# A change to a kernel

A Trainium2 kernel in raw Bass. Each change is traced through the code before it is run; then its result is given, and at the end why.

## The inputs

From the reference program:

~~~python
D_MODEL = 1024
BATCH = 1
SEQ = 512
DEPTH = 1
CHUNK = 64
N_META = 16
D_CONV = D_MODEL // 4
CONV_WIDTH = 31
N_Q_HEADS = 8
N_KV_HEADS = 2
HEAD_DIM = 64
D_ATTN = N_Q_HEADS * HEAD_DIM
D_KV = N_KV_HEADS * HEAD_DIM
WINDOW = 128
N_PREV_CHUNKS = WINDOW // CHUNK - 1
N_HGRN_HEADS = 4
HGRN_DIM = 64
D_HGRN = N_HGRN_HEADS * HGRN_DIM
D_MIX = D_CONV + D_ATTN + D_HGRN
IN_SPLITS = (2 * D_CONV, D_ATTN, D_KV, D_KV, D_HGRN, D_HGRN, D_HGRN, D_HGRN)
D_IN_PROJ = 2 * D_CONV + D_ATTN + 2 * D_KV + 4 * D_HGRN
N_GROUPS = 4
EXPERTS_PER_GROUP = 8
N_EXPERTS = N_GROUPS * EXPERTS_PER_GROUP
TOP_K = 2
D_EXPERT = D_MODEL // 4
EPS = 1e-6
kernel_name = "hymba_chunked_conv_swa_hgrn2_hmoe"
_drawn_inputs = setup_inputs
def setup_inputs(seed: int = 0) -> dict:
    key = jax.random.key(seed)
    ks = jax.random.split(key, 24)
    def n(k, shape, scale):
        return scale * jax.random.normal(k, shape, jnp.float32)
    return {
        "x": n(ks[0], (BATCH, SEQ, D_MODEL), 1.0),
        "meta_tokens": n(ks[1], (N_META, D_MODEL), 1.0),
        "mix_norm": 1.0 + n(ks[2], (DEPTH, D_MODEL), 0.02),
        "w_in": n(ks[3], (DEPTH, D_MODEL, D_IN_PROJ), D_MODEL ** -0.5),
        "conv_dw_w": n(ks[4], (DEPTH, CONV_WIDTH, D_CONV), CONV_WIDTH ** -0.5),
        "conv_dw_b": n(ks[5], (DEPTH, D_CONV), 0.02),
        "conv_ln_g": 1.0 + n(ks[6], (DEPTH, D_CONV), 0.02),
        "conv_ln_b": n(ks[7], (DEPTH, D_CONV), 0.02),
        "attn_sinks": n(ks[8], (DEPTH, N_Q_HEADS), 0.5),
        "hgrn_lb_logits": n(ks[9], (DEPTH, D_HGRN), 0.5),
        "hgrn_norm_g": 1.0 + n(ks[10], (DEPTH, D_HGRN), 0.02),
        "w_out": n(ks[11], (DEPTH, D_MIX, D_MODEL), D_MIX ** -0.5),
        "ffn_norm": 1.0 + n(ks[12], (DEPTH, D_MODEL), 0.02),
        "w_router_group": n(ks[13], (DEPTH, D_MODEL, N_GROUPS), D_MODEL ** -0.5),
        "b_router_group": n(ks[14], (DEPTH, N_GROUPS), 0.01),
        "w_router_expert": n(ks[15], (DEPTH, D_MODEL, N_EXPERTS), D_MODEL ** -0.5),
        "b_router_expert": n(ks[16], (DEPTH, N_EXPERTS), 0.01),
        "w_exp_gate": n(ks[17], (DEPTH, N_EXPERTS, D_MODEL, D_EXPERT), D_MODEL ** -0.5),
        "w_exp_up": n(ks[18], (DEPTH, N_EXPERTS, D_MODEL, D_EXPERT), D_MODEL ** -0.5),
        "w_exp_down": n(ks[19], (DEPTH, N_EXPERTS, D_EXPERT, D_MODEL), D_EXPERT ** -0.5),
        "final_norm": 1.0 + n(ks[20], (D_MODEL,), 0.02),
    }
def setup_inputs(seed=0):
    import zlib
    import numpy as np
    out = dict(_drawn_inputs(seed))
    spreads = {}
    factors = {'conv_ln_g': 9.369,
     'conv_ln_b': 3.949,
     'attn_sinks': 15.319,
     'hgrn_norm_g': 11.845,
     'b_router_group': 11.442,
     'b_router_expert': 12.745,
     'final_norm': 8.67,
     'ffn_norm': 2.673}
    for name, (base, spread) in spreads.items():
        noise = np.random.default_rng([zlib.crc32(name.encode()), seed]).standard_normal(out[name].shape)
        drawn = base * np.exp(spread * noise) if base else spread * noise
        out[name] = __import__('jax').numpy.asarray(drawn.astype(out[name].dtype))
    for name, factor in factors.items():
        out[name] = (out[name] * factor).astype(out[name].dtype)
    return out
~~~

## The kernel

This version passes the check below. Parts that the changes do not touch are left out, as marked.

~~~python
import numpy as np
import concourse.bass as bass
from concourse import mybir
from collections import namedtuple
from contextlib import ExitStack
F32 = mybir.dt.float32
I32 = mybir.dt.int32
U32 = mybir.dt.uint32
ALU = mybir.AluOpType
ACT = mybir.ActivationFunctionType
AX = mybir.AxisListType.X
P = 128
D = 1024
KT = D // P
SEQ = 512
NT = SEQ // P
META = 16
# ... lines 18 to 20 left out
HD = 64
NQ, NKV = 8, 2
NE, NG, EPG = 32, 4, 8
# ... lines 24 to 40 left out
ET = NT - 1
# ... lines 42 to 103 left out
K_ID = 0
# ... lines 105 to 111 left out
K_MASK = K_RESET + SEQ
# ... lines 113 to 119 left out
K_DEAD = K_MASK
# ... lines 121 to 125 left out
EDGE = META + 2 * P
# ... lines 127 to 161 left out
def trunk(nc, x, w_in, attn_sinks, w_out, ffn_norm, w_router_group, b_router_group, w_router_expert,
          b_router_expert, final_norm, w_exp, turned, params, table, normed, expert_out, resid, out):
    ctx = ExitStack()
    with ctx:
        def sb(name, shape, dt=F32, of=ctx):
            return of.enter_context(nc.sbuf_tensor(name, shape, dt))
        def sem(name):
            return ctx.enter_context(nc.semaphore(name))
        bank_pair = [ctx.enter_context(nc.psum_tensor(f"bank_pair{i}", [P, 1024], F32)) for i in range(4)]
        bank = [bank_pair[i // 2][:, i % 2 * 512:(i % 2 + 1) * 512] for i in range(8)]
# ... lines 172 to 174 left out
        cst = sb("cst", [P, K_ALL])
# ... lines 176 to 179 left out
        gathered = sb("gathered", [P, D])[:, :]
# ... lines 181 to 183 left out
        area_m = sb("area_m", [P, KT * SEQ])
        area_g = sb("area_g", [P, KT * D_IN])
        at = [0]
        def cut(area, n, shape=None):
            a = area[:, at[0]:at[0] + n]
            at[0] += n
            return a
# ... lines 191 to 193 left out
        xr = [kept[:, j * D:(j + 1) * D] for j in range(NT - 1)] + [xs[:, NT - 1, :]]
        hT = area_h[:, :].rearrange("p (k t) -> p k t", k=KT)
        mixT = area_m[:, :].rearrange("p (k t) -> p k t", k=KT)
        TT = META + SEQ
        raw = area_x[:, :].rearrange("p (k t) -> p k t", k=KT)
        warm = area_m[:, 0:3 * P]
        root = area_m[:, 2 * SEQ + 2 * TT:2 * SEQ + 3 * TT]
# ... lines 201 to 209 left out
        early_sums = area_g[:, at[0]:at[0] + 3 * PARTS]
        late_from = at[0] + 3 * PARTS
# ... lines 212 to 220 left out
        assert at[0] >= late_from
# ... lines 222 to 225 left out
        at[0] = KT * D_IN - (4 * SEQ + 2 * NT * KW + NT * P + P + KT)
        assert at[0] >= 7 * PIECE
# ... lines 228 to 233 left out
        vp = cut(area_g, NT * P).rearrange("p (j e) -> p j e", j=NT)
        vm = cut(area_g, P)
# ... lines 236 to 243 stand in the diff
        hgrn_cols = [w_in_sb[:, k, C_HQ:C_HQ + 1024] for k in range(3, 7)]
        k2 = hgrn_cols[0].rearrange("p (c i e) -> p c i e", c=NC_, i=2)
# ... lines 246 to 249 left out
        at[0] = 7 * KT * DE
# ... lines 251 to 257 left out
        assert at[0] <= KT * D_IN
        sig = area_m[:, 2 * SEQ:2 * SEQ + 2 * TT].rearrange("p (c t) -> p c t", c=2)
        ed = [area_m[:, 2 * SEQ:4 * SEQ].rearrange("p (c t) -> p c t", c=2),
              area_m[:, 4 * SEQ:6 * SEQ].rearrange("p (c t) -> p c t", c=2)]
# ... lines 262 to 270 left out
        ident = cst[:, K_ID:K_ID + P]
        eps = cst[:, K_EPS:K_EPS + 1]
        one = cst[:, K_ONE:K_ONE + 1]
        ss, rstd = stat[:, 0:5], stat[:, 5:10]
        d_cst, d_rest, d_par, d_sink = sem("d_cst"), sem("d_rest"), sem("d_par"), sem("d_sink")
        d_x = [sem(f"d_x{j}") for j in range(NT)]
        d_win = [sem(f"d_win{i}") for i in range(7)]
# ... lines 278 to 285 stand in the diff
        b_ready = sem("b_ready"); lev_d = sem("lev_d"); lev_e = sem("lev_e"); lev_w = sem("lev_w")
        kb_ready = sem("kb_ready"); kbT = sem("kbT"); k2_a = sem("k2_a")
        u_done = sem("u_done"); state_done = sem("state_done"); g_done = sem("g_done"); g_used = sem("g_used")
        o_done = sem("o_done"); o_taken = sem("o_taken"); osq_done = sem("osq_done"); ms_done = sem("ms_done"); orstd = sem("orstd"); y_h = sem("y_h")
        conv_done = sem("conv_done"); conv_means = sem("conv_means"); cen_done = sem("cen_done")
        conv_factor = sem("conv_factor"); cnorm = sem("cnorm"); y_c = sem("y_c")
        s_done = sem("s_done"); s_ready = sem("s_ready"); p_exp = sem("p_exp"); p_ready = sem("p_ready")
        pT = sem("pT"); pa_ready = sem("pa_ready"); pb_ready = sem("pb_ready"); pv = sem("pv"); y_a = sem("y_a")
        sums_ready = sem("sums_ready"); part_made = sem("part_made")
        first_copied = sem("first_copied"); parts_added = sem("parts_added"); first_out = sem("first_out")
# ... lines 296 to 302 left out
        xf = area_h[:, 0:NT * D].rearrange("p (j d) -> p j d", j=NT)
        xg = [xf[:, 2, :], gathered]
        x_picked = xg[0]
        assert PIECE == 2 * D and XS == 2
        xT = [area_m[:, i * KT * P:(i + 1) * KT * P].rearrange("p (k c) -> p k c", k=KT) for i in range(2)]
        yb = [area_m[:, 2 * KT * P + i * D:2 * KT * P + (i + 1) * D] for i in range(2)]
        sg, ab, aT = (cst[:, K_MEAN + i * P:K_MEAN + (i + 1) * P] for i in range(3))
        ye = [a[:, 0:NT * D].rearrange("p (j d) -> p j d", j=NT) for a in (slot_of[5], slot_of[4])]
        at[0] = 0
        NR = NG + NE
        late = area_m[:, 3 * D:4 * D]
# ... lines 314 to 318 left out
        assert at[0] <= D and 2 * NT * P == D
        early_slot = area_m[:, 0:2 * ET * ROWS_A].rearrange("p (i c) -> p i c", i=2 * ET)
        assert 2 * ET * ROWS_A <= ET * P
        at[0] = SEQ
        early_val, early_of = (cut(area_m, 2 * ET * SLOTS).rearrange("p (k j n) -> p k j n", k=2, j=ET) for _ in range(2))
        at[0] = 0
# ... lines 325 to 327 left out
        at[0] = 10
        gm, m1, m2, gsum, wd = (cut(stat, NT) for _ in range(5))
        gexp = cut(stat, NT * NG).rearrange("p (j n) -> p j n", j=NT)
        at[0] = K_DEAD + KT * NR + 4 * P
        logit = cut(cst, NT * NR).rearrange("p (j n) -> p j n", j=NT)
        t4, oh4 = (cut(cst, NT * NG).rearrange("p (j n) -> p j n", j=NT) for _ in range(2))
# ... lines 334 to 336 left out
        assert at[0] <= K_IOTA
        rank, sum3, sum3_late = ev, t32[:, 0, :], t32[:, 1, :]
        at[0] = K_RESET + P
# ... lines 340 to 342 left out
        assert at[0] <= K_MASK
        at[0] = NT * D
        falling, code, code_last, cap = (cut(area_h, NE) for _ in range(4))
        assert at[0] <= KT * (META + SEQ)
        at[0] = K_DEAD
# ... lines 348 to 363 left out
        assert at[0] <= K_DEAD + KT * NR + 4 * P
        mix_flat = cut(cst, NT * P)
        mix = mix_flat.rearrange("p (j c) -> p j c", j=NT)
# ... lines 367 to 373 stand in the diff
        d_xg = [sem(f"d_xg{i}") for i in range(XS)]; d_sc = [sem(f"d_sc{i}") for i in range(2)]
        xT_made = sem("xT_made"); xT_lo = sem("xT_lo"); xT_hi = sem("xT_hi")
        gu_done = sem("gu_done"); sg_ready = sem("sg_ready"); act_ready = sem("act_ready")
        aT_made = sem("aT_made"); aT_ready = sem("aT_ready"); dn_done = sem("dn_done"); y_lo = sem("y_lo"); y_hi = sem("y_hi")
        nstep = sem("nstep"); diag_ready = sem("diag_ready"); first_sum = sem("first_sum")
        d_fill = sem("d_fill"); mix_made = sem("mix_made"); mix_turned = sem("mix_turned"); mix_ready = sem("mix_ready"); mixed = sem("mixed")
        picked_rows = sem("picked_rows"); rows_picked = sem("rows_picked")
        m_free = sem("m_free"); m_w = sem("m_w"); m_col = sem("m_col"); m_xg = sem("m_xg")
        m_xT = sem("m_xT"); m_xTr = sem("m_xTr"); m_gu = sem("m_gu"); m_sg = sem("m_sg"); m_act = sem("m_act")
        m_aT = sem("m_aT"); m_aTr = sem("m_aTr"); m_down = sem("m_down"); m_ylo = sem("m_ylo"); m_yhi = sem("m_yhi"); m_sc = sem("m_sc")
        summed = sem("summed"); ostat = sem("ostat"); o_ready = sem("o_ready"); d_out = sem("d_out")
        passed = sem("passed")
# ... lines 386 to 437 left out
        def mixer_sync(sp):
# ... lines 439 to 463 left out
            sp.dma_start(xr[ET], x[0, ET * P:, :]).then_inc(d_resid, 16)
# ... lines 465 to 481 left out
            sp.wait_ge(wr_ready, 1)
# ... lines 483 to 489 left out
            sp.dma_start(resid[ET * P:, :], xr[ET]).then_inc(d_spill, 16)
# ... lines 491 to 496 left out
        def mixer_scalar(act):
            an = [0]
            def step(ins):
                an[0] += 1
                ins.then_inc(a_step, 1)
                act.wait_ge(a_step, an[0])
# ... lines 503 to 505 left out
            for k in range(KT):
# ... lines 507 to 513 stand in the diff
            act.preload_act_table_set("sigmoid_and_others")
            def keys_out(half):
                for g in range(2):
                    for to in range(2):
                        dst, s = slice(to * HD, to * HD + HD), slice(g * HD, g * HD + HD)
                        src = half_of("k", half)[s, META * (1 - half):].rearrange("p (j t) -> p j t", j=2)
                        if half == 0:
                            meta_k = half_of("k", 0)[s, 0:META].unsqueeze(1).to_broadcast([HD, NT, META])
# ... lines 522 to 527 left out
            def first_copy(n):
                act.wait_ge(part_made, part_count(n, P1))
                nc.scalar.activation(head_of(n, 1), part_bank(n, "A")[:, lead_of(n):EDGE], ACT.Copy,
                                     scale=HD ** -0.5 if n[0] == "q" else 1.0).then_inc(first_copied, 1)
            def first_tile(n, func):
                act.wait_ge(part_made, part_count(n, P2))
                nc.scalar.activation(head_of(n, 0), part_bank(n, "A")[:, lead_of(n):EDGE], func,
                                     scale=HD ** -0.5 if n[0] == "q" else 1.0).then_inc(first_out, 1)
# ... lines 536 to 539 left out
            for i in range(2):
                act.wait_ge(hT_v, KT + 5 + 2 * (i + 1))
# ... lines 542 to 564 left out
            def values_out(i):
# ... lines 566 to 569 left out
                if i + 1 < NT:
                    nc.scalar.activation(vp[0:HD, i + 1, :], src[HD:P, 0:P], ACT.Copy).then_inc(a_step, 1); an[0] += 1
# ... lines 572 to 597 left out
            for j in range(1, NT):
                nc.scalar.activation(vp[HD:HD + META, j, :], src[0:META, 0:P], ACT.Copy).then_inc(a_step, 1); an[0] += 1
            nc.scalar.activation(vm[0:META, :], src[0:META, 0:P], ACT.Copy).then_inc(a_step, 1); an[0] += 1
            for ti in range(2):
                s = src[32 * ti + 32:32 * ti + 32 + META, :]
                nc.scalar.activation(v2m[0:META, ti, :], s[:, 0:HD], ACT.Copy).then_inc(a_step, 1); an[0] += 1
                last = nc.scalar.activation(v2m[HD:HD + META, ti, :], s[:, HD:P], ACT.Copy)
# ... lines 605 to 609 left out
            def keys_turned(half):
                for ti in range(2):
                    src = bank[5 + ti][half * HD:half * HD + HD, :].rearrange("p (r h e) -> p r h e", r=4, h=2)
                    for hp in range(2):
                        nc.scalar.activation(k2[hp * HD:hp * HD + HD, half::2, ti, :], src[:, :, hp, :], ACT.Copy).then_inc(k2_a, 1)
# ... lines 615 to 619 left out
            for hp in range(2):
                nc.scalar.activation(k2m[hp * HD:hp * HD + META, :, :], src[:, :, hp, :], ACT.Copy).then_inc(k2_a, 1)
# ... lines 622 to 625 left out
            nc.scalar.activation(osq, mixT[:, 0:2, :], ACT.Square).then_inc(conv_factor, 1)
# ... lines 627 to 631 left out
            for i in range(2):
                nc.scalar.activation(mixT[:, i, :], mixT[:, i, :], ACT.Silu, scale=cols[:, 72 + i:73 + i],
# ... lines 634 to 636 left out
            nc.scalar.activation(mixT[:, 6:8, :], mixT[:, 6:8, :], ACT.Silu).then_inc(y_c, 1)
            act.preload_act_table_set("natural_log_exp_and_others")
            def head_squares(ti):
                if ti == 0:
                    act.wait_ge(o_done, 1)
                    nc.scalar.activation(qf[:, ti, :], bank[7][:, :], ACT.Square).then_inc(osq_done, 1)
                    nc.scalar.activation(o_sb[:, ti, :], bank[7][:, :], ACT.Copy).then_inc(o_taken, 1)
                else:
# ... lines 645 to 651 stand in the diff
            def probs(u):
                act.wait_ge(s_ready, u + 1)
                i = u % 3
                for h in range(4):
                    lo = HD if u < 2 else 0
                    nc.scalar.activation(sc[i][:, h, lo:], sc[i][:, h, lo:], ACT.Exp, bias=mx[i][:, h:h + 1],
                                         accum_out=rs[i][:, h:h + 1]).then_inc(a_step, 1); an[0] += 1
                nc.scalar.activation(es[i], es[i], ACT.Exp).then_inc(p_exp, 1)
            def tile_a(u):
# ... lines 661 to 663 left out
                lo = META if u < 2 else HD + META
# ... lines 665 to 669 left out
            def heads_out(u):
# ... lines 671 to 673 left out
                    act.wait_ge(cnorm, 2)
                src = bank[4][:, 0:256].rearrange("p (i t) -> p i t", i=2)
# ... lines 676 to 682 stand in the diff
                act.wait_ge(xfT, 2 * j + 2)
                src = bank[TURN_BANK[j, 1]][:, :].rearrange("p (k t) -> p k t", k=4)
                nc.scalar.activation(mixT[:, 4:8, j * P:(j + 1) * P], src, ACT.Copy).then_inc(hfT_a, 1)
# ... lines 686 to 713 left out
            def weights():
                act.wait_ge(wdiff, 1)
                nc.scalar.activation(gexp, gexp, ACT.Exp).then_inc(wexp, 1)
                act.wait_ge(wdiff, 2)
                nc.scalar.activation(wd, wd, ACT.Exp).then_inc(wexp, 1)
                act.preload_act_table_set("silu_and_others")
            return weights
        def mixer_vector(dve):
            vn = [0]
            def step(ins):
                vn[0] += 1
                ins.then_inc(v_step, 1)
                dve.wait_ge(v_step, vn[0])
            def mark(ins):
                vn[0] += 1
# ... lines 729 to 737 stand in the diff
                    w = w_in_sb[:, k, C_GATE:C_GATE + 256]
                    V.tensor_scalar(w, w, cols[:, 62 + k:63 + k], None, ALU.mult).then_inc(gate_w, 1)
            def square_added(k):
                dve.wait_ge(squared, k + 1)
                if k >= 2:
                    dve.wait_ge(sq_added, k - 1)
                V.tensor_tensor(hT[:, 0, :], hT[:, 0, :], hT[:, k, :], ALU.add).then_inc(sq_added, 1)
# ... lines 745 to 764 left out
            def add_part(n, o):
# ... lines 766 to 776 left out
                if n[0] == "q":
                    V.scalar_tensor_tensor(out=dst, in0=part, scalar=HD ** -0.5, in1=other, op0=ALU.mult, op1=ALU.add).then_inc(parts_added, 1)
# ... lines 779 to 807 left out
            dve.wait_ge(root_ready, 1)
            for k in range(KT):
                V.scalar_tensor_tensor(out=hT[:, k, :], in0=raw[:, k, :], scalar=cols[:, 62 + k:63 + k], in1=root,
                                       op0=ALU.mult, op1=ALU.mult).then_inc(hT_v, 1)
            dve.wait_ge(product, made("gate1"))
            dve.wait_ge(hT_v, KT)
            lo, hi = slice(0, KH), slice(KH, KT)
            V.tensor_tensor(tw1, hT[:, lo, EDGE:], hT[:, lo, META:EDGE], ALU.subtract).then_inc(hT_v, 1)
            V.tensor_copy(tw2[:, :, 0:META], hT[:, lo, 0:META]).then_inc(hT_v, 1)
            dve.wait_ge(hT_v, KT + 1)
            V.tensor_tensor(tw2[:, :, META:], hT[:, hi, EDGE:], tw1, ALU.subtract).then_inc(hT_v, 1)
            V.tensor_tensor(tw3, hT[:, hi, EDGE:], hT[:, lo, EDGE:], ALU.subtract).then_inc(hT_v, 1)
            dve.wait_ge(hT_v, KT + 3)
            V.tensor_tensor(tw4, hT[:, hi, 0:EDGE], tw2, ALU.subtract).then_inc(hT_v, 1)
            for i in range(2):
                for h in range(2):
                    V.tensor_tensor(sig[:, i, half_cols(h)], half_of(f"gate{i}", h), root[:, half_cols(h)], ALU.mult).then_inc(hT_v, 1)
# ... lines 825 to 869 left out
            V.tensor_tensor(ed[0].rearrange("p i (c t) -> p i c t", t=CHUNK),
                            bc[:, :, :, CHUNK - 1:CHUNK].to_broadcast([P, 2, NC_, CHUNK]), bc, ALU.subtract).then_inc(lev_d, 1)
# ... lines 872 to 912 left out
            V.tensor_tensor(osq[:, 0, :], mixT[:, 0, :], mixT[:, 1, :], ALU.add).then_inc(conv_done, 1)
# ... lines 914 to 966 left out
            def hgrn_out(ti):
# ... lines 968 to 970 left out
                V.scalar_tensor_tensor(out=mixT[:, 6 + ti, :], in0=o_sb[:, ti, :], scalar=cols[:, 76 + ti:77 + ti],
                                       in1=mixT[:, 6 + ti, :], op0=ALU.mult, op1=ALU.mult).then_inc(y_h, 1)
            add_part("q1", C22)
            for n in range(2 * (nl + 1)):
# ... lines 975 to 979 left out
                if l == nl:
                    g, a = (v.rearrange("p (c t) -> p c t", t=CHUNK) for v in (bank[2 + n % 2][:, :], A[:, ti, :]))
                    V.tensor_tensor(a, g, m.unsqueeze(1).to_broadcast([P, NC_, CHUNK]), ALU.mult).then_inc(g_used, 1)
# ... lines 983 to 988 left out
                if n == MEANS_AT:
                    dve.wait_ge(conv_means, 1)
                    for i in range(2):
                        V.tensor_tensor(mixT[:, i, :], mixT[:, i, :], bank[7][:, :], ALU.subtract).then_inc(cen_done, 1)
# ... lines 993 to 997 left out
                if n == NORM_AT:
                    dve.wait_ge(conv_factor, 3)
                    for i in range(2):
                        V.tensor_tensor(mixT[:, i, :], mixT[:, i, :], ed[0][:, 0, :], ALU.mult).then_inc(cnorm, 1)
# ... lines 1002 to 1012 left out
            def normed_rows(j):
# ... lines 1014 to 1016 left out
                dve.wait_ge(fstat, j + 1)
                V.scalar_tensor_tensor(out=xf[:, j, :], in0=xr[j], scalar=rstd[:, j:j + 1], in1=gain,
                                       op0=ALU.mult, op1=ALU.mult).then_inc(xf_ready, 1)
            def router_half(j, n=0):
# ... lines 1021 to 1023 left out
                V.tensor_copy(dst, src).then_inc(hfT_v, 1)
# ... lines 1025 to 1031 left out
            def select(js, logits_in, n_logits):
                dve.wait_ge(logits, n_logits)
                for j in js:
                    dve.wait_ge(fstat, j + 1)
# ... lines 1036 to 1088 left out
            def early_rows():
# ... lines 1090 to 1098 left out
                V.tensor_tensor(early_slot, cst[:, K_IOTA:K_IOTA + ROWS_A].unsqueeze(1).to_broadcast(by_row),
                                early_row.rearrange("p k j -> p (k j)").unsqueeze(2).to_broadcast(by_row), ALU.is_equal).then_inc(match, 1)
# ... lines 1101 to 1104 left out
            def early_known():
                mark(V.tensor_tensor(rank[:, 0:ET, :], rank_early, code.unsqueeze(1).to_broadcast([P, ET, NE]), ALU.add))
# ... lines 1107 to 1115 left out
            for u in range(U):
# ... lines 1117 to 1128 left out
                else:
# ... lines 1130 to 1133 left out
                    if u + 2 < U:
                        biased(u + 2)
# ... lines 1136 to 1142 stand in the diff
                    router_half(0)
                if u >= 5 and u % 2 == 1:
                    normed_rows((u - 5) // 2)
# ... lines 1146 to 1153 stand in the diff
            dve.wait_ge(v_step, vn[0])
            step(V.tensor_tensor(sum3, both[:, 0, :], both[:, 1, :], ALU.add))
            mark(V.tensor_tensor(early_val, picked[:, :, 0:ET, 0:SLOTS],
                                 tok2[:, :, 0:ET].unsqueeze(3).to_broadcast([P, 2, ET, SLOTS]), ALU.mult))
# ... lines 1158 to 1169 left out
            V.tensor_tensor(gexp, logit[:, :, 0:NG], gm.unsqueeze(2).to_broadcast([P, NT, NG]), ALU.subtract).then_inc(wdiff, 1)
            V.tensor_tensor(wd, m2, m1, ALU.subtract).then_inc(wdiff, 1)
# ... lines 1172 to 1178 left out
            def sort_in():
# ... lines 1180 to 1197 left out
                V.tensor_tensor(rest_is.rearrange("p (e r) -> p e r", e=len(REST[0])),
                                cst[:, K_IOTA + 1:K_IOTA + 1 + ROWS_B].unsqueeze(1).to_broadcast(by_rest),
                                rest_rank.unsqueeze(2).to_broadcast(by_rest), ALU.is_equal).then_inc(rest_in, 1)
# ... lines 1201 to 1233 left out
            def places():
# ... lines 1235 to 1265 left out
                for k in range(2):
                    for j in range(0, NT, 2):
                        V.tensor_tensor(slot_is[:, k, j:j + 2, :], cst[:, K_IOTA:K_IOTA + P].unsqueeze(1).to_broadcast([P, 2, P]),
                                        row_f[:, k, j:j + 2].unsqueeze(2).to_broadcast([P, 2, P]), ALU.is_equal).then_inc(match, 1)
# ... lines 1270 to 1276 left out
            def spare_in():
                step(V.tensor_tensor(diag[0:NE, :], incl[0:NE, :], ident[0:NE, 0:NE], ALU.mult))
                step(V.tensor_reduce(incl_col[0:NE, :], diag[0:NE, :], AX, ALU.add))
                V.tensor_scalar(upto[0:NE, :], cst[0:NE, K_IOTA:K_IOTA + NE], incl_col[0:NE, :], None, ALU.is_ge).then_inc(order_in, 1)
            def spares():
# ... lines 1282 to 1284 left out
                dve.wait_ge(wexp, 1)
                step(V.tensor_reduce(gsum, gexp, AX, ALU.add))
                dve.wait_ge(wexp, 2)
# ... lines 1288 to 1304 left out
                dve.wait_ge(mix_turned, 2 + h)
                V.tensor_copy(gain_out[:, h * 512:(h + 1) * 512], bank[7][:, :]).then_inc(mix_ready, 1)
# ... lines 1307 to 1318 stand in the diff
                        ins = T.matmul(half_of(n, h), w_in_sb[:, k, COL[n]:COL[n] + P], raw[:, k, half_cols(h)],
                                       start=(k == 0), stop=(k == KT - 1))
                    if k == KT - 1:
                        ins.then_inc(product, 1)
                if k == KT - 3:
                    pe.wait_ge(d_cst, 16)
# ... lines 1325 to 1331 stand in the diff
                for h, t in enumerate((slice(0, cut_of("k")), slice(cut_of("k"), TT))):
                    ins = T.matmul(half_of("k", h), w_in_sb[:, k, C_K:C_K + P], hT[:, k, t], start=(k == 0), stop=(k == KT - 1))
            ins.then_inc(product, 1)
            def fast_part(n, o):
# ... lines 1336 to 1340 left out
                if o == P1:
                    pe.wait_ge(d_win[LOAD_OF["q" if n[0] == "q" else n]], 16)
                    w, h, out_b = w_lo[:, :, one], h_lo[:, :, first:EDGE], acc[0][:, first:EDGE]
                elif o == P6:
                    pe.wait_ge(hT_v, KT + 3)
                    pe.wait_ge(sums_ready, 4 * f + 4)
                    w, h, out_b = w_parts[f][:, 1], tw2[:, :, first:EDGE], acc[1][:, first:EDGE]
                elif o == P5:
                    if f == 0:
                        pe.wait_ge(evac, taken("k"))
                    w, h, out_b = w_parts[f][:, 0], tw1, acc[2][:, META:EDGE]
                elif o == P2:
                    pe.wait_ge(first_copied, f + 1)
                    w, h, out_b = w_hi[:, :, one], h_hi[:, :, first:EDGE], acc[0][:, first:EDGE]
                elif o == P7:
                    pe.wait_ge(hT_v, KT + 5)
                    pe.wait_ge(parts_added, added_count(n, U2))
                    w, h, out_b = w_lo[:, :, two], tw3, acc[1][:, META:EDGE]
                elif o == P3:
                    pe.wait_ge(parts_added, added_count(n, S15))
                    w, h, out_b = w_parts[f][:, 2], h_hi[:, :, EDGE:], acc[2][:, META:EDGE]
                else:
                    pe.wait_ge(parts_added, added_count(n, C22))
                    w, h, out_b = w_hi[:, :, two], tw4[:, :, first:EDGE], acc[1][:, first:EDGE]
                for k in range(KH):
                    ins = T.matmul(out_b, w[:, k, :], h[:, k, :], start=(k == 0 and o in (P1, P6, P5)), stop=(k == KH - 1),
# ... lines 1367 to 1494 left out
            def hgrn_means(ti):
                pe.wait_ge(osq_done, ti + 1)
                pe.wait_ge(o_taken, ti + 1)
                T.matmul(bank[7][:, :], cst[:, K_HEAD:K_HEAD + P], qf[:, ti, :], start=True, stop=True).then_inc(ms_done, 1)
            def turn(u):
# ... lines 1500 to 1505 left out
                for h in range(4):
                    T.transpose(bank[5][0:HD + META - lo, h * P:(h + 1) * P], sc[i][:, h, lo:HD + META], ident)
                    ins = T.transpose(bank[6][:, h * P:(h + 1) * P], sc[i][:, h, HD + META:], ident)
                ins.then_inc(pT, 1)
            def values(u):
# ... lines 1511 to 1515 left out
                e = slice(g * HD, g * HD + HD)
                pa_of, pb_of = (a.rearrange("p (r h t) -> p h r t", r=2, h=2) for a in (pa, pb))
                outs = [bank[4][h * HD:h * HD + HD, 0:2 * P].rearrange("p (r t) -> p r t", r=2) for h in range(2)]
                for h, o in enumerate(outs):
                    if p == 0:
                        T.matmul(o, vm[0:META, e], pa_of[0:META, h], start=True, stop=False)
                    else:
                        T.matmul(o, vp[0:HD + META, p, e], pa_of[0:HD + META, h], start=True, stop=False)
# ... lines 1524 to 1526 left out
            def project(i, ks=range(KT)):
                j, n = i // 2, i % 2
                if i == 0:
                    pe.wait_ge(y_c, 2)
                    pe.wait_ge(orstd, 3)
                if n == 0:
                    pe.wait_ge(y_a, 2 * j + 2)
                if j == 0:
                    pe.wait_ge(d_wout[n], 16)
                if i >= 1:
                    pe.wait_ge(h2_done, i)
                for k in ks:
                    if i == 0 and k == 6:
                        pe.wait_ge(y_h, 2)
                    ins = T.matmul(bank[7][:, :], mixT[:, k, j * P:(j + 1) * P], w_out_sb[:, n, k, :],
                                   start=(k == 0), stop=(k == KT - 1))
                if k == KT - 1:
                    ins.then_inc(oproj, 1)
            def router_turn(j, n):
                pe.wait_ge(h2_done, 2 * j + n + 1)
                for k in range(4):
# ... lines 1548 to 1558 stand in the diff
            pe.wait_ge(first_out, FAST.index("q1"))
            pe.wait_ge(parts_added, added_count("q1", C21))
# ... lines 1561 to 1563 left out
            for u in range(U):
# ... lines 1565 to 1572 left out
                elif u >= 2:
                    project(u - 2)
# ... lines 1575 to 1578 left out
                    router_turn(j, 1)
                values(u)
# ... lines 1581 to 1590 stand in the diff
                T.matmul(o[:, 0:3 * NE], tri, both[:, 0:3, :], start=True, stop=False)
                T.matmul(o[:, NE:3 * NE], ones, both[:, 0:2, :], start=False, stop=False)
                T.matmul(o[:, 2 * NE:3 * NE], ones, both[:, 0, :], start=False, stop=True).then_inc(ranks, 1)
            def early_lists():
                pe.wait_ge(match, 1)
                vals = early_val.rearrange("p k j n -> p (k j) n")
                for i in range(2 * ET):
                    for n in range(2):
                        T.matmul(bank[2][n * ROWS_A:(n + 1) * ROWS_A, 0:EARLY], early_slot[:, i, :], vals[:, i, n::2],
# ... lines 1600 to 1611 stand in the diff
            early_lists()
            project(7, range(3, KT))
            pe.wait_ge(hfT_v, 4)
            router(3, bank[6], range(4))
# ... lines 1616 to 1618 left out
            pe.wait_ge(hfT_v, 5)
            router(3, bank[6], range(4, KT)).then_inc(logits, 1)
        def mixer_gpsimd(pool):
            Q = nc.gpsimd
            Q.dma_start(sink[:, :], attn_sinks.to_broadcast([P, NQ])).then_inc(d_sink, 16)
            pool.wait_ge(product, 1)
            Q.dma_start(rbias[:, 0:NG], b_router_group[0:1, :].to_broadcast([P, NG])).then_inc(d_rt, 16)
# ... lines 1626 to 1632 stand in the diff
                pool.wait_ge(xf_ready, j + 1)
                Q.dma_start(normed[j * P:(j + 1) * P, :], xf[:, j, :]).then_inc(d_norm, 16)
# ... lines 1635 to 1642 left out
        def turn_x(T, src):
            cols_of = src.rearrange("p (d k) -> p k d", k=KT)
            for k in range(KT):
                ins = T.transpose(bank[2 + k // 4][:, (k % 4) * P:(k % 4 + 1) * P], cols_of[:, k, :], ident)
            return ins
        def gate_up(T, out_b, x, slot, ks):
            for k in ks:
                for h in range(2):
                    ins = T.matmul(out_b[h * BC:(h + 1) * BC, 0:2 * P], x[:, k, :],
                                   w_gate_up[slot][:, :, k, h * P:(h + 1) * P], start=(k == 0), stop=(k == KT - 1))
            return ins
        def gate_up_small(T, out_b, x, slot, ks):
            for k in ks:
                for q in range(4):
                    ins = T.matmul(out_b[q * 32:(q + 1) * 32, 0:P], x[:, k, :],
# ... lines 1658 to 1660 left out
        def turn_act(T):
            return T.transpose(bank[4][:, 0:P], ab, ident)
        def turn_act_small(T):
            return T.transpose(bank[4][:, 0:BC], ab[BC:P, :], ident[BC:P, BC:P])
        def down(T, out_b, slot):
            for f in range(2):
                for n in range(2):
                    ins = T.matmul(out_b[n * BC:(n + 1) * BC, :], aT[:, f * BC:(f + 1) * BC],
                                   w_down[slot][:, f, n * 512:(n + 1) * 512], start=(f == 0), stop=(f == 1))
            return ins
        def down_small(T, out_b, slot):
            for f in range(2):
                for n in range(4):
                    ins = T.matmul(out_b[n * 32:(n + 1) * 32, 0:256], aT[:, f * 32:(f + 1) * 32],
# ... lines 1675 to 1691 left out
        def rows_back(queue, with_resid):
            for j in BACK:
                if with_resid and j == ET:
                    queue.dma_start(xr[j], resid[j * P:(j + 1) * P, :]).then_inc(d_spill, 16)
# ... lines 1696 to 1741 left out
        def experts_scalar(act, weights):
# ... lines 1743 to 1813 left out
            def row_stats(j, s, src):
                A_.activation(area_w[:, JUNK:JUNK + D], src, ACT.Square, accum_out=ss[:, j:j + 1]).then_inc(nstep, 1)
                act.wait_ge(nstep, s + 2 * j + 1)
                A_.activation(rstd[:, j:j + 1], ss[:, j:j + 1], ACT.Ln, bias=eps, scale=1.0 / D).then_inc(nstep, 1)
# ... lines 1818 to 1839 left out
        def experts_vector(dve, sort_in, order, experts, words, places, index, spare_in, spares, last_rows, last_rows_turned, gain_taken):
# ... lines 1841 to 1867 left out
            def row_weights():
                dve.wait_ge(gu_done, ROOM_FROM)
                for k in range(2):
                    V.tensor_scalar(weight_of[:, k, :], ident, w_rest[:, k, ET:ET + 1], None, ALU.mult).then_inc(diag_ready, 1)
# ... lines 1872 to 1945 left out
            with dve.If(more > 0):
                V.tensor_copy(xr[ET], total).then_inc(summed, 1)
# ... lines 1948 to 2136 left out
        def experts_gpsimd(pool):
            Q = nc.gpsimd
# ... lines 2139 to 2141 left out
            def rows_in(i):
# ... lines 2143 to 2146 left out
                Q.indirect_dma_start(xg[buffer_of(i)], None, normed[0:n, :], index_of(i, idx_eg, idx_g),
                                     bounds_check=n - 1, oob_is_err=False).then_inc(d_xg[buffer_of(i)], 16)
            def rows_out(i):
                pool.wait_ge(y_lo, END_OF[i] + 1)
                pool.wait_ge(y_hi, END_OF[i] + 1)
                Q.indirect_dma_start(expert_out, index_of(i, idx_es, idx_s),
                                     yb[i % 2], None, bounds_check=2 * SEQ - 1, oob_is_err=False).then_inc(d_sc[i % 2], 16)
            def column(dst, idx, m, steps):
                Q.tensor_copy(dst, idx[0:BC, bass.ds(m + COLUMNS, 1)]).then_inc(m_col, 1)
# ... lines 2156 to 2158 left out
            pool.wait_ge(routed, 1)
            early_in, late_in = ([i for i in GATHERED if KIND[i] == k] for k in ("early", "late"))
# ... lines 2161 to 2167 stand in the diff
            pool.wait_ge(d_norm, 16 * NT)
            pool.wait_ge(routed, 2)
# ... lines 2170 to 2172 left out
            for i in range(2, LAST):
# ... lines 2174 to 2176 left out
                if i == GAIN_AFTER:
                    pool.wait_ge(mix_made, NT)
                    Q.dma_start(gain_out[0:1, :], final_norm.rearrange("(a d) -> a d", a=1)).then_inc(d_gain, 16)
# ... lines 2180 to 2186 left out
            with pool.If(more > 0):
                with pool.Fori(0, more) as m:
# ... lines 2189 to 2191 left out
                    Q.indirect_dma_start(xg[0][0:BC, :], None, normed,
# ... lines 2193 to 2198 left out
                    Q.indirect_dma_start(expert_out, bass.IndirectOffsetOnAxis(ap=col_s.bitcast(U32), axis=0),
# ... lines 2200 to 2259 left out
~~~

## The check

Each version is built for the chip and then run in the instruction-level simulator with its race detector on. The run must end, and the outputs must be finite and agree with the reference within bounds. A version can fail by a data race, a semaphore race, a deadlock, NaN or inf, wrong values, a read of memory that it has not written, or a refusal by the build. The simulator fills memory that was never written with NaN and refuses most reads of bytes that still belong to an earlier tile.

## Change 1, to the kernel above

~~~diff
--- before.py
+++ after.py
@@ -236,8 +236,11 @@
         at[0] += KT
         ffn_gain = cols[:, 78:78 + KT]
         va = cst[:, K_RESET:K_RESET + NT * P].rearrange("p (j e) -> p j e", j=NT)
+        wr = gathered[:, 0:KT * HD].rearrange("p (k n) -> p k n", k=KT)
+        by_half = gathered[:, KT * HD:KT * HD + ET * P]
         at[0] = K_DEAD
-        wr = cut(cst, KT * (NG + NE)).rearrange("p (k n) -> p k n", k=KT)
+        fold = cut(cst, NG + NE)
+        at[0] = K_DEAD + KT * (NG + NE)
         h_low = cut(cst, 4 * P).rearrange("p (k t) -> p k t", k=4)
         gain = area_h[:, 3 * D:4 * D]
         gain_out = gain
@@ -278,8 +281,8 @@
         d_wout = [sem("d_wout0"), sem("d_wout1")]
         d_resid = sem("d_resid")
         d_gate = [sem(f"d_gate{i}") for i in range(3)]
-        warm_ready = sem("warm_ready"); gate_w = sem("gate_w"); squared = sem("squared"); sq_added = sem("sq_added")
-        ss_done = sem("ss_done"); root_ready = sem("root_ready"); hT_v = sem("hT_v")
+        gate_w = sem("gate_w"); squared = sem("squared"); sq_added = sem("sq_added")
+        root_ready = sem("root_ready"); hT_v = sem("hT_v")
         product = sem("product"); evac = sem("evac"); glu_done = sem("glu_done")
         a_step = sem("a_step"); v_step = sem("v_step")
         kf_steps = sem("kf_steps"); gates = sem("gates")
@@ -367,7 +370,7 @@
         assert at[0] <= K_IOTA
         oproj = sem("oproj"); h2_done = sem("h2_done"); fstat = sem("fstat"); xf_ready = sem("xf_ready")
         d_norm = sem("d_norm"); xfT = sem("xfT"); hfT_a = sem("hfT_a"); hfT_v = sem("hfT_v"); d_rt = sem("d_rt"); d_gain = sem("d_gain")
-        logits = sem("logits"); wdiff = sem("wdiff"); wexp = sem("wexp")
+        logits = sem("logits"); by_half_made = sem("by_half_made"); by_half_out = sem("by_half_out"); wdiff = sem("wdiff"); wexp = sem("wexp")
         wr_ready = sem("wr_ready"); counts = sem("counts"); order_in = sem("order_in"); ordered = sem("ordered")
         tables = sem("tables"); picks = sem("picks"); ranks = sem("ranks"); match = sem("match"); slots = sem("slots"); routed = sem("routed"); rest_in = sem("rest_in")
         d_gu = [sem(f"d_gu{i}") for i in range(RING)]; d_dn = [sem(f"d_dn{i}") for i in range(RING)]; d_spill = sem("d_spill")
@@ -507,7 +510,7 @@
                 act.wait_ge(d_x[k // 2], 16)
                 nc.scalar.activation(hT[:, k, :], raw[:, k, :], ACT.Square).then_inc(squared, 1)
             act.wait_ge(d_cst, 16)
-            act.wait_ge(ss_done, 1)
+            act.wait_ge(ms_done, 1)
             for h in range(2):
                 step(nc.scalar.activation(root[:, half_cols(h)], bank[4 + h][:, 0:HALF], ACT.Ln, bias=eps, scale=1.0 / D))
             nc.scalar.activation(root, root, ACT.Exp, scale=-0.5).then_inc(root_ready, 1)
@@ -645,7 +648,7 @@
                     act.wait_ge(o_taken, ti + 1)
                     nc.scalar.activation(qf[:, ti, :], o_sb[:, ti, :], ACT.Square).then_inc(osq_done, 1)
             def head_factor(ti):
-                act.wait_ge(ms_done, ti + 1)
+                act.wait_ge(ms_done, ti + 2)
                 nc.scalar.activation(o_factor[:, ti, :], bank[7][:, :], ACT.Ln, bias=eps).then_inc(orstd, 1)
                 act.wait_ge(orstd, 2 * ti + 1)
                 nc.scalar.activation(o_factor[:, ti, :], o_factor[:, ti, :], ACT.Exp, scale=-0.5).then_inc(orstd, 1)
@@ -676,7 +679,7 @@
                 nc.scalar.activation(mixT[:, 2 + 2 * g:4 + 2 * g, p * P:(p + 1) * P], src, ACT.Copy).then_inc(y_a, 1)
             def second_norm(j):
                 act.wait_ge(h2_done, 2 * j + 2)
-                step(nc.scalar.activation(xf[:, j, :] if j < ET else gathered, xr[j], ACT.Square, accum_out=ss[:, j:j + 1]))
+                step(nc.scalar.activation(xf[:, j, :] if j < ET else area_m[:, 2 * SEQ:4 * SEQ], xr[j], ACT.Square, accum_out=ss[:, j:j + 1]))
                 step(nc.scalar.activation(rstd[:, j:j + 1], ss[:, j:j + 1], ACT.Ln, bias=eps, scale=1.0 / D))
                 nc.scalar.activation(rstd[:, j:j + 1], rstd[:, j:j + 1], ACT.Exp, scale=-0.5).then_inc(fstat, 1)
             def router_half(j):
@@ -729,9 +732,10 @@
                 ins.then_inc(v_step, 1)
                 return vn[0]
             V = nc.vector
-            V.memset(warm, 0.0).then_inc(warm_ready, 1)
+            V.memset(warm, 0.0).then_inc(gate_w, 1)
             mark(V.memset(glu[:, :, 0:TAPS - 1], 0.0))
             mark(V.memset(vp[:, :, :], 0.0))
+            mark(V.memset(gathered, 0.0))
             def gate_weights(i):
                 dve.wait_ge(d_gate[i], 16)
                 for k in range(GATE_KS[i].start, GATE_KS[i].stop):
@@ -1136,7 +1140,8 @@
                     tile_b(u)
                 if u == 3:
                     dve.wait_ge(d_rt, 64)
-                    V.tensor_tensor(wr, wr, ffn_gain.unsqueeze(2).to_broadcast([P, KT, NR]), ALU.mult).then_inc(wr_ready, 1)
+                    step(V.tensor_tensor(fold, ident[:, 0:NR], ident[:, HD:HD + NR], ALU.add))
+                    V.tensor_tensor(wr[:, :, 0:NR], wr[:, :, 0:NR], ffn_gain.unsqueeze(2).to_broadcast([P, KT, NR]), ALU.mult).then_inc(wr_ready, 1)
                     mark(V.tensor_scalar(falling, cst[:, K_IOTA:K_IOTA + NE], -1.0, float(NE), ALU.mult, ALU.add))
                     build_codes()
                 if u == U - 1:
@@ -1146,8 +1151,13 @@
             residual(5)
             router_half(1)
             router_half(2)
+            def halves_out(j0, j1):
+                dve.wait_ge(by_half_made, j1 - 1)
+                V.tensor_copy(by_half[:, j0 * P:j1 * P], bank[j1 - 1][:, j0 * P:j1 * P]).then_inc(by_half_out, 1)
+            halves_out(0, 2)
             for k in range(2):
                 mark(V.tensor_scalar(tok2[:, k], cst[:, K_TOK:K_TOK + NT], float(k * SEQ - FAR), None, ALU.add))
+            halves_out(2, 3)
             normed_rows(2)
             select(range(ET), bank[0], ET)
             dve.wait_ge(picks, ET)
@@ -1307,12 +1317,12 @@
             return sort_in, order, experts, words, places, index, spare_in, spares, last_rows, last_rows_turned, gain_taken
         def mixer_tensor(pe):
             T = nc.tensor
-            pe.wait_ge(warm_ready, 1)
+            pe.wait_ge(gate_w, 1)
             for _ in range(3):
                 T.matmul(bank[7][:, 0:2 * P], warm[:, 0:P], warm[:, P:3 * P], start=True, stop=True)
             for k in range(KT):
                 pe.wait_ge(d_x[k // 2], 16)
-                pe.wait_ge(gate_w, k + 1)
+                pe.wait_ge(gate_w, k + 2)
                 for i in range(2):
                     n = f"gate{i}"
                     for h in range(2):
@@ -1325,7 +1335,7 @@
                     pe.wait_ge(sq_added, KT - 1)
                     for h in range(2):
                         ins = T.matmul(bank[4 + h][:, 0:HALF], cst[:, K_ONE:K_ONE + P], hT[:, 0, half_cols(h)], start=True, stop=True)
-                    ins.then_inc(ss_done, 1)
+                    ins.then_inc(ms_done, 1)
             pe.wait_ge(d_win[LOAD_OF["k"]], 16)
             for k in range(KT):
                 pe.wait_ge(hT_v, k + 1)
@@ -1548,11 +1558,9 @@
                     ins = T.transpose(bank[TURN_BANK[j, n]][:, k * P:(k + 1) * P], xr[j][:, (4 * n + k) * P:(4 * n + k + 1) * P], ident)
                 ins.then_inc(xfT, 1)
             def router(j, out_b, ks):
-                if j == 0:
-                    pe.wait_ge(wr_ready, 1)
                 for k in ks:
-                    src = h_low[:, k, :] if j == NT - 1 and k < 4 else mixT[:, k, j * P:(j + 1) * P]
-                    ins = T.matmul(out_b[:, j * NR:(j + 1) * NR], src, wr[:, k, :], start=(k == 0), stop=(k == KT - 1))
+                    src = h_low[:, k, :] if k < 4 else mixT[:, k, j * P:(j + 1) * P]
+                    ins = T.matmul(out_b[:, j * NR:(j + 1) * NR], src, wr[:, k, 0:NR], start=(k == 0), stop=(k == KT - 1))
                 return ins
             hgrn_output(0, range(NC_ // 2))
             pe.wait_ge(g_used, 2 * (nl + 1))
@@ -1581,10 +1589,18 @@
                 if u == 1:
                     scores(4)
                     hgrn_means(1)
-            def router_of(j):
-                pe.wait_ge(hfT_a, j + 1)
-                pe.wait_ge(hfT_v, j + 1)
-                router(j, bank[0], range(KT)).then_inc(logits, 1)
+            def router_halves(j0, j1):
+                pe.wait_ge(wr_ready, 1)
+                pe.wait_ge(hfT_a, j1)
+                pe.wait_ge(hfT_v, j1)
+                for k in range(KT):
+                    h = k % 2
+                    ins = T.matmul(bank[j1 - 1][h * HD:(h + 1) * HD, j0 * P:j1 * P], wr[:, k, :], mixT[:, k, j0 * P:j1 * P],
+                                   start=k < 2, stop=k >= KT - 2)
+                ins.then_inc(by_half_made, 1)
+            def router_fold(j):
+                pe.wait_ge(by_half_out, max(j, 1))
+                T.matmul(bank[0][:, j * NR:(j + 1) * NR], by_half[:, j * P:(j + 1) * P], fold, start=True, stop=True).then_inc(logits, 1)
             def early_ranks():
                 pe.wait_ge(picks, ET)
                 o = bank[1]
@@ -1600,12 +1616,15 @@
                                  start=(i == 0), stop=(i == 2 * ET - 1))
                 T.matmul(bank[2][:, EARLY:EARLY + SLOTS], ones, sum3[:, 0:SLOTS], start=True, stop=True).then_inc(slots, 1)
             tri, ones = cst[:, K_TRI:K_TRI + P], cst[:, K_ONE:K_ONE + P]
-            router_of(0)
             router_turn(2, 0)
             router_turn(2, 1)
-            router_of(1)
-            router_of(2)
-            project(6)
+            router_halves(0, 2)
+            router_halves(2, 3)
+            router_fold(0)
+            router_fold(1)
+            project(6, range(2))
+            router_fold(2)
+            project(6, range(2, KT))
             early_ranks()
             router_turn(3, 0)
             project(7, range(3))
@@ -1626,7 +1645,7 @@
             Q.dma_start(rbias[:, NG:], b_router_expert[0:1, :].to_broadcast([P, NE])).then_inc(d_rt, 16)
             pool.wait_ge(g_used, 2 * (len(LEVELS) + 1))
             Q.dma_start(wr[:, :, 0:NG], w_router_group[0].rearrange("(k p) n -> p k n", p=P)).then_inc(d_rt, 16)
-            Q.dma_start(wr[:, :, NG:], w_router_expert[0].rearrange("(k p) n -> p k n", p=P)).then_inc(d_rt, 16)
+            Q.dma_start(wr[:, :, NG:NG + NE], w_router_expert[0].rearrange("(k p) n -> p k n", p=P)).then_inc(d_rt, 16)
             pool.wait_ge(part_made, part_count("q1", P4))
             Q.dma_start(gain, ffn_norm[0:1, :].to_broadcast([P, D])).then_inc(d_gain, 16)
             for j in range(ET):
@@ -2161,7 +2180,7 @@
             rows_in(early_in[0])
             pool.wait_ge(xf_ready, NT)
             Q.dma_start(normed[ET * P:, :], xf[:, ET, :]).then_inc(d_norm, 16)
-            pool.wait_ge(fstat, NT)
+            pool.wait_ge(logits, NT)
             rows_in(early_in[1])
             pool.wait_ge(d_fill, 32)
             rows_out(0)
~~~

### Trace

1. Inventory, in diff order.
 - `wr` moves from `cst` to `gathered[:, 0:512]`, with 64 columns per k. `by_half` is `gathered[:, 512:896]`. `fold` takes `cst` K_DEAD..+36. `h_low` stays at K_DEAD+288.
 - `warm_ready` and `ss_done` go. `by_half_made` and `by_half_out` come.
 - ACT waits `ms_done` 1 for the first norm. `head_factor` waits `ti + 2`.
 - `second_norm(3)` dumps its squares into `area_m[:, 1024:2048]`.
 - DVE increments `gate_w` on the `warm` memset and zeroes `gathered`.
 - At u == 3, `fold` is built and `wr[:, :, 0:36]` is scaled.
 - `halves_out` copies banks 1 and 2 to `by_half`.
 - PE waits `gate_w` 1, then k + 2; `ms_done` gets an extra increment.
 - `router` now serves only j = 3. `router_halves` and `router_fold` replace `router_of`, and the tail is reordered.
 - The Pool expert DMA is bounded to `NG:NG + NE`. `rows_in(early_in[1])` waits `logits` instead of `fstat`.

2. Sizes. 8*64 + 3*128 = 896 ≤ 1024, so the views fit in `gathered`. `fold` ends at K_DEAD+36, below `h_low` at +288. Two semaphores are removed and two added.

3. `gate_w`. The memset gives 1 and the eight scalings give 2..9. PE asks for 1, then 2..9. All increments come from one DVE queue, which the Trainium skill (PSUM page) calls strict FIFO, so value 1 is always the memset. The counts agree.

4. `ms_done`. The sum of squares gives 1, `hgrn_means(0)` 2, `hgrn_means(1)` 3. ACT waits 1, then 2 and 3. All three are PE matmuls, which complete in program order. No other printed wait uses it.

5. Who writes `wr` columns 36..63? `mark(V.memset(gathered, 0.0))` does, and no DMA touches them. Does that memset precede the Pool DMAs? Pool waits on `g_used` at 2*(levels+1). DVE raises that much later, and a later `step` on DVE waits on the `v_step` count that includes this memset. Both `wr` DMAs count in `d_rt` (64 = four DMAs), which the scaling waits for. The bytes are defined and ordered.

6. `fold` over the mask. `fold` overwrites the start of K_MASK at u == 3. The old DMA overwrote the same place after `g_used`; the new write follows `d_rt` 64, whose later DMAs followed that `g_used`. The `step` orders `fold` before `wr_ready`, which PE waits on. Values: column n is 1 at partitions n and 64+n, which sums the two halves.

7. `router_halves(0, 2)` by hand. k = 0 writes `bank[1][0:64, 0:256]` with start, k = 1 writes `bank[1][64:128, 0:256]` with start, k = 2..5 accumulate, and k = 6, 7 stop. The halves lie in different quadrants, so neither start clears the other's bits. Operands are [128,64] and [128,256], giving 64 by 256, legal. The second call uses `bank[2][:, 256:384]`. Both halves take full K, so these are column tiles and not row tiles.

8. Copies and folds. `halves_out(0, 2)` waits `by_half_made` 1 and copies columns 0:256 from bank 1. `halves_out(2, 3)` waits 2 and copies 256:384 from bank 2. Folds 0 and 1 wait `by_half_out` 1, fold 2 waits 2. Each has out [128,36] in bank 0 at j*36, and each raises `logits`, so `select(range(ET), bank[0], ET)` sees 3. One PSUM operand per DVE copy is legal. The zero rows 36..63 meet zeros of `fold`, with no NaN.

9. Can the chain stall? DVE does residual(5), router_half(1), router_half(2), then waits for the halves. PE does both turns (`h2_done` 5 and 6), then halves at `hfT` 2, halves at 3, folds. The turns of j = 2 are issued before DVE's router_half(2) needs them. `project(6)` waits `h2_done` 6, already reached. No cycle appears in printed lines; ACT's order is left out.

10. Is the split of `project(6)` safe? `project(6, range(2))` opens bank 7, `router_fold(2)` writes bank 0, then the rest continues bank 7. Only k = 7 raises `oproj`. The group is not disturbed.

11. Banks 1 and 2 later. `early_ranks` writes bank 1 after `picks`, and `early_lists` bank 2 after `match`. Both are DVE increments after its two copies, so the readers are done.

12. Banks before, and the moved turns. The old `router_of(0)` made PE wait `hfT_a` 1 and `hfT_v` 1 before `router_turn(2, 0)`; now the turn waits only `h2_done` 5. Could turn 2 reuse a bank that turn 0's evacuation still reads? For `router_turn(2, 1)`, `h2_done` 6 comes from residual(5), after DVE's `router_half(0)`. That ACT's half is covered by it is not shown, since ACT's order is left out. Likewise `router_halves(0, 2)` waits only `hfT` 2, so bank 1 must not be a bank of turn 2. `TURN_BANK` is left out, so neither collision can be shown. Bank 2 is covered against turn 2 by the wait for 3.

13. `area_m[:, 1024:2048]` is mixT k = 2, 3. `second_norm(3)` waits `h2_done` 8, which follows `project(7)` on PE, hence also both `router_halves`. `router(3)` uses `h_low` for k < 4. Widths match (1024). `early_slot` ends by 384. `early_val` and `early_of` start at 512 and take 12*SLOTS; `sum3[:, 0:SLOTS]` over NE = 32 columns bounds this by 384, so they end by 896. `yb` begins at 2048 and `late` at 3072. `xT[1]` is exactly this range: its data comes later, and the final `select` makes DVE wait `fstat` 4 for j = 3, while ACT's own writes follow the `a_step` wait in `step`. No overlap in time is shown.

14. `gathered` reused as `xg[1]`. `rows_in(early_in[1])` waits `logits` 4. Folds give three and `router(3, bank[6], range(4, KT))` the fourth, the last read of `wr`; PE order covers `by_half`. The old `fstat` wait guarded only the dump, which has moved. `early_in[0]` goes out earlier, and `buffer_of` is left out; the old wait stood only before `early_in[1]`, consistent with buffer 0 for the first.

15. `fold` overwritten? Tiles cut at K_DEAD formerly shared `wr`, read until `logits` 4; `fold` is read only until `logits` 3. That lifetime is shorter.

16. Weighing. Every printed count, shape and lifetime agrees. The riskiest access is the gather into `gathered` over `wr` and `by_half`, closed by `pool.wait_ge(logits, NT)`. The remaining doubt is `TURN_BANK` against bank 1 and the dropped wait before turn 2; a fault there would be a PSUM race. The forecast is a pass.

Verdict before the run: it passes the check (chance of passing: 75 in 100).

### Result

The version passed the check. It also gave the right result on a Trainium2 chip.

## Why change 1 passed

A near version produced NaN or inf:

~~~text
NonfiniteError: bank_pair1 has 4992 nan elements, 7.6171875%
~~~

From that version to this one:

~~~diff
--- before.py
+++ after.py
@@ -736,5 +736,5 @@
             mark(V.memset(glu[:, :, 0:TAPS - 1], 0.0))
             mark(V.memset(vp[:, :, :], 0.0))
-            mark(V.memset(wr[:, :, NG + NE:], 0.0))
+            mark(V.memset(gathered, 0.0))
             def gate_weights(i):
                 dve.wait_ge(d_gate[i], 16)
~~~

The risky place is `gathered`, which is also the gather destination `xg[1]`. The kernel before the change filled all 1024 columns by the dump `xf[:, j, :] if j < ET else gathered`. The change moves that dump to `area_m`, so nothing but new writes can make the bytes defined.

`wr` covers columns 0 to 511 and `by_half` 512 to 895; columns 896 to 1023 have no other writer before the gather. The gather itself, `bounds_check=n - 1, oob_is_err=False`, likely leaves rows with an out-of-range index untouched. `V.memset(gathered, 0.0)` keeps those rows finite.

The near version zeroed only `wr[:, :, NG + NE:]`. Its message names `bank_pair1`, which holds banks 2 and 3, the target of `turn_x`. There `cols_of` takes columns with stride 8, so columns 896 to 1023 land on 16 partitions in each of the four blocks of a bank. 4992 is 7.6171875% of 65536, one bank of 128 by 512, and 4992 = 4 * 16 * 78: likely 78 unfilled rows.

The rule that unwritten memory is NaN comes from the check; the ranges come from the code; the row count is inferred.

The trace in hindsight. The pass was forecast without reaching its main cause, though. Step 5 credits the memset only with `wr` columns 36 to 63, which the near version also zeroed. Step 2 counts 896 of 1024 without asking who fills the other 128. Step 14 orders the gather into `gathered` but overlooks that the moved dump had also filled the rows a gather may skip.

Steps 9 and 12 rested on left-out ACT lines and `TURN_BANK`; step 11 on the unprinted increment of `picks`; step 14 on the unprinted `buffer_of`. The passing run reported no deadlock and no PSUM race, which settles the doubts of steps 9 and 12 for the simulator. The chip run gave the right result.

To carry over. When a change moves a scratch write off a buffer that later receives a gather with `oob_is_err=False`, check that every column of the buffer is still written beforehand, including rows the gather may skip.
